# MLP activation: the squared ReLU and its high/low operand split shared between the scalar and vector engines

A Trainium2 kernel in raw Bass, reviewed for correctness before it was run.

## The reference

~~~python
import jax, jax.numpy as jnp
from jax import lax
import numpy as np
import math
D_MODEL = 1024
BATCH = 1
SEQ = 256
DEPTH = 2
N_HEADS = 8
N_KV_HEADS = 2
HEAD_DIM = 64
ATTN_WIDTH = N_HEADS * HEAD_DIM
KV_WIDTH = N_KV_HEADS * HEAD_DIM
WINDOW = 128
ROT_DIM = HEAD_DIM // 4
ROPE_THETA = 500000.0
HGRN_HEADS = 4
HGRN_HEAD_DIM = 128
HGRN_WIDTH = HGRN_HEADS * HGRN_HEAD_DIM
CHUNK = 64
NORM_EPS = 1e-6
MASK_VALUE = -1e30
SPLITS = (ATTN_WIDTH, KV_WIDTH, KV_WIDTH, ATTN_WIDTH,
          HGRN_WIDTH, HGRN_WIDTH, HGRN_WIDTH, HGRN_WIDTH,
          D_MODEL, D_MODEL)
IN_WIDTH = 2 * ATTN_WIDTH + 2 * KV_WIDTH + 4 * HGRN_WIDTH + 2 * D_MODEL
def rms_norm(x, w):
    xf = x.astype(jnp.float32)
    y = xf * lax.rsqrt(jnp.mean(xf * xf, axis=-1, keepdims=True) + NORM_EPS)
    return (y * w.astype(jnp.float32)).astype(x.dtype)
def partial_rope(x, positions):
    half = ROT_DIM // 2
    inv_freq = jnp.power(ROPE_THETA, -jnp.arange(half, dtype=jnp.float32) * (2.0 / ROT_DIM))
    ang = positions.astype(jnp.float32)[..., None] * inv_freq
    cos = jnp.cos(ang)[:, :, None, :]
    sin = jnp.sin(ang)[:, :, None, :]
    xr = x[..., :ROT_DIM].astype(jnp.float32)
    x1, x2 = xr[..., :half], xr[..., half:]
    rot = jnp.concatenate([x1 * cos - x2 * sin, x2 * cos + x1 * sin], axis=-1)
    return jnp.concatenate([rot.astype(x.dtype), x[..., ROT_DIM:]], axis=-1)
def sliding_window_attention(q, k, v, sinks):
    B, T = q.shape[0], q.shape[1]
    nb = T // WINDOW
    G = N_HEADS // N_KV_HEADS
    qb = q.astype(jnp.float32).reshape(B, nb, WINDOW, N_KV_HEADS, G, HEAD_DIM) * (HEAD_DIM ** -0.5)
    def band(a):
        a = a.astype(jnp.float32).reshape(B, nb, WINDOW, N_KV_HEADS, HEAD_DIM)
        prev = jnp.pad(a[:, :-1], ((0, 0), (1, 0), (0, 0), (0, 0), (0, 0)))
        return jnp.concatenate([prev, a], axis=2)
    kb, vb = band(k), band(v)
    blk = jnp.arange(nb)[:, None]
    qpos = blk * WINDOW + jnp.arange(WINDOW)[None, :]
    kpos = (blk - 1) * WINDOW + jnp.arange(2 * WINDOW)[None, :]
    delta = qpos[:, :, None] - kpos[:, None, :]
    mask = (delta >= 0) & (delta < WINDOW) & (kpos[:, None, :] >= 0)
    s = jnp.einsum('bnqhgd,bnkhd->bhgnqk', qb, kb)
    s = jnp.where(mask, s, MASK_VALUE)
    sink = sinks.astype(jnp.float32).reshape(N_KV_HEADS, G)[None, :, :, None, None, None]
    m = jnp.maximum(jnp.max(s, axis=-1, keepdims=True), sink)
    p = jnp.exp(s - m)
    p = p / (jnp.sum(p, axis=-1, keepdims=True) + jnp.exp(sink - m))
    o = jnp.einsum('bhgnqk,bnkhd->bnqhgd', p, vb)
    return o.reshape(B, T, ATTN_WIDTH)
def hgrn2_recurrence(q, k, v, logf):
    B, T, H, Dk = q.shape
    Dv = v.shape[-1]
    n = T // CHUNK
    def chunks(a):
        return a.reshape(B, n, CHUNK, H, a.shape[-1]).transpose(1, 0, 3, 2, 4)
    causal = jnp.tril(jnp.ones((CHUNK, CHUNK), dtype=bool))[:, :, None]
    def step(S, blk):
        qc, kc, vc, gc = blk
        G = jnp.cumsum(gc, axis=-2)
        diff = G[:, :, :, None, :] - G[:, :, None, :, :]
        decay = jnp.exp(jnp.where(causal, diff, MASK_VALUE))
        scores = jnp.einsum('bhtd,bhsd,bhtsd->bhts', qc, kc, decay)
        o = (jnp.einsum('bhts,bhsv->bhtv', scores, vc)
             + jnp.einsum('bhtd,bhdv->bhtv', qc * jnp.exp(G), S))
        G_end = G[:, :, -1:, :]
        S = (S * jnp.exp(G_end)[:, :, 0, :, None]
             + jnp.einsum('bhsd,bhsv->bhdv', kc * jnp.exp(G_end - G), vc))
        return S, o
    S0 = jnp.zeros((B, H, Dk, Dv), jnp.float32)
    _, o = lax.scan(step, S0, (chunks(q), chunks(k), chunks(v), chunks(logf)))
    return o.transpose(1, 0, 3, 2, 4).reshape(B, T, H, Dv)
def first_inputs(seed: int = 0) -> dict:
    key = jax.random.key(seed)
    ks = jax.random.split(key, 12)
    f32 = jnp.float32
    x = jax.random.normal(ks[0], (BATCH, SEQ, D_MODEL), f32)
    offsets = jax.random.randint(ks[1], (BATCH, 1), 0, 1024, dtype=jnp.int32)
    positions = (jnp.arange(SEQ, dtype=jnp.int32)[None, :] + offsets).astype(jnp.int32)
    norm_w = 1.0 + 0.02 * jax.random.normal(ks[2], (DEPTH, D_MODEL), f32)
    w_in = jax.random.normal(ks[3], (DEPTH, D_MODEL, IN_WIDTH), f32) * D_MODEL ** -0.5
    attn_sinks = 0.5 * jax.random.normal(ks[4], (DEPTH, N_HEADS), f32)
    hgrn_norm_w = 1.0 + 0.02 * jax.random.normal(ks[5], (DEPTH, HGRN_HEAD_DIM), f32)
    w_up_attn = jax.random.normal(ks[6], (DEPTH, ATTN_WIDTH, D_MODEL), f32) * ATTN_WIDTH ** -0.5
    w_up_hgrn = jax.random.normal(ks[7], (DEPTH, HGRN_WIDTH, D_MODEL), f32) * HGRN_WIDTH ** -0.5
    w_out = jax.random.normal(ks[8], (DEPTH, D_MODEL, D_MODEL), f32) * D_MODEL ** -0.5
    lb_logits = 0.1 * jax.random.normal(ks[9], (DEPTH, HGRN_WIDTH), f32)
    final_norm_w = 1.0 + 0.02 * jax.random.normal(ks[10], (D_MODEL,), f32)
    return {'x': x, 'positions': positions, 'norm_w': norm_w, 'w_in': w_in,
            'attn_sinks': attn_sinks, 'hgrn_norm_w': hgrn_norm_w, 'w_up_attn': w_up_attn,
            'w_up_hgrn': w_up_hgrn, 'w_out': w_out, 'lb_logits': lb_logits,
            'final_norm_w': final_norm_w}
def first_block(x, positions, norm_w, w_in, attn_sinks, hgrn_norm_w, w_up_attn, w_up_hgrn,
              w_out, lb_logits, final_norm_w):
    B, T, _ = x.shape
    split_points = [int(s) for s in np.cumsum(SPLITS)[:-1]]
    lb_soft = jax.nn.softmax(lb_logits.astype(jnp.float32), axis=0)
    lb_all = jnp.cumsum(lb_soft, axis=0) - lb_soft[0]
    for layer in range(DEPTH):
        h = rms_norm(x, norm_w[layer])
        proj = h @ w_in[layer]
        (q, k, v, z_attn, q_h, f_h, i_h, g_h, gate_attn, gate_hgrn) = jnp.split(proj, split_points, axis=-1)
        q = partial_rope(q.reshape(B, T, N_HEADS, HEAD_DIM), positions)
        k = partial_rope(k.reshape(B, T, N_KV_HEADS, HEAD_DIM), positions)
        v = v.reshape(B, T, N_KV_HEADS, HEAD_DIM)
        a = sliding_window_attention(q, k, v, attn_sinks[layer]).astype(x.dtype) * jax.nn.silu(z_attn)
        lb = lb_all[layer]
        fx = f_h.astype(jnp.float32)
        logf = jnp.log(lb + (1.0 - lb) * jax.nn.sigmoid(fx))
        kin = (1.0 - lb) * jax.nn.sigmoid(-fx)
        qin = jax.nn.silu(q_h.astype(jnp.float32))
        heads = lambda t: t.reshape(B, T, HGRN_HEADS, HGRN_HEAD_DIM)
        o = hgrn2_recurrence(heads(qin), heads(kin), heads(i_h.astype(jnp.float32)), heads(logf))
        o = o * lax.rsqrt(jnp.mean(o * o, axis=-1, keepdims=True) + NORM_EPS) * hgrn_norm_w[layer].astype(jnp.float32)
        b = o.reshape(B, T, HGRN_WIDTH).astype(x.dtype) * jax.nn.silu(g_h)
        merged = (jax.nn.sigmoid(gate_attn) * (a @ w_up_attn[layer])
                  + jax.nn.sigmoid(gate_hgrn) * (b @ w_up_hgrn[layer]))
        x = x + merged @ w_out[layer]
    return rms_norm(x, final_norm_w)
N_MIXERS = 2
N_A = (DEPTH + 1) // 2
N_B = DEPTH // 2
A_HEADS = 16
A_QK_DIM = 64
A_V_DIM = 64
A_KV_RANK = 256
IDX_HEADS = 8
IDX_DIM = 64
TOPK_MAX = 256
A_SPLITS = [A_HEADS * A_QK_DIM,
            A_HEADS * A_QK_DIM + A_KV_RANK,
            A_HEADS * A_QK_DIM + A_KV_RANK + IDX_HEADS * IDX_DIM,
            A_HEADS * A_QK_DIM + A_KV_RANK + IDX_HEADS * IDX_DIM + IDX_DIM]
A_IN = A_SPLITS[-1] + IDX_HEADS
B_HEADS = 8
B_HEAD_DIM = 64
B_QK = 2 * B_HEADS * B_HEAD_DIM
B_IN = 3 * B_QK
REL_BUCKETS = 32
REL_MAX_DIST = 128
BIAS_HEADS = A_HEADS
D_FF = 4 * D_MODEL
Q_BLOCK = 128
LN_EPS = 1e-5
NEG = -1e30
DN_ALPHA = (2 * DEPTH) ** 0.25
DN_BETA = (8 * DEPTH) ** -0.25
def _layer_norm(x, g, b):
    xf = x.astype(jnp.float32)
    mu = jnp.mean(xf, -1, keepdims=True)
    var = jnp.mean(jnp.square(xf - mu), -1, keepdims=True)
    return ((xf - mu) * lax.rsqrt(var + LN_EPS)).astype(x.dtype) * g + b
def _rms_norm(x, g):
    xf = x.astype(jnp.float32)
    return (xf * lax.rsqrt(jnp.mean(xf * xf, -1, keepdims=True) + LN_EPS)).astype(x.dtype) * g
def _rel_bucket(dist):
    n = jnp.maximum(dist, 0)
    max_exact = REL_BUCKETS // 2
    nf = jnp.maximum(n, 1).astype(jnp.float32)
    large = max_exact + (jnp.log(nf / max_exact) / math.log(REL_MAX_DIST / max_exact)
                         * (REL_BUCKETS - max_exact)).astype(jnp.int32)
    large = jnp.minimum(large, REL_BUCKETS - 1)
    return jnp.where(n < max_exact, n, large)
def _to_blocks(a):
    B, S = a.shape[:2]
    return jnp.moveaxis(a.reshape(B, S // Q_BLOCK, Q_BLOCK, *a.shape[2:]), 1, 0)
def _from_blocks(a):
    nb, B, Q = a.shape[:3]
    return jnp.moveaxis(a, 0, 1).reshape(B, nb * Q, *a.shape[3:])
def _dsa_mixer(h, w_in, kv_norm, w_uk, w_uv, w_o, rel_bias):
    B, S, _ = h.shape
    topk = min(TOPK_MAX, S // 4)
    proj = h @ w_in
    q, ckv, iq, ik, iw = jnp.split(proj, A_SPLITS, axis=-1)
    q = q.reshape(B, S, A_HEADS, A_QK_DIM)
    ckv = _rms_norm(ckv, kv_norm)
    iq = iq.reshape(B, S, IDX_HEADS, IDX_DIM)
    iw = iw * (IDX_HEADS ** -0.5 * IDX_DIM ** -0.5)
    pos = jnp.arange(S, dtype=jnp.int32)
    def block(args):
        qb, iqb, iwb, tpos = args
        idx_logits = jnp.einsum('bqhd,bsd->bhqs', iqb, ik).astype(jnp.float32)
        score = jnp.einsum('bhqs,bqh->bqs', jax.nn.relu(idx_logits), iwb.astype(jnp.float32))
        causal = pos[None, :] <= tpos[:, None]
        score = jnp.where(causal[None], score, -jnp.inf)
        _, sel = lax.top_k(score, topk)
        valid = sel <= tpos[None, :, None]
        kv_sel = jax.vmap(lambda cb, ib: cb[ib])(ckv, sel)
        q_lat = jnp.einsum('bqhd,hdr->bqhr', qb, w_uk) * (A_QK_DIM ** -0.5)
        logits = jnp.einsum('bqhr,bqkr->bhqk', q_lat, kv_sel).astype(jnp.float32)
        bias = rel_bias[_rel_bucket(tpos[None, :, None] - sel)]
        logits = logits + jnp.transpose(bias, (0, 3, 1, 2))
        logits = jnp.where(valid[:, None], logits, NEG)
        p = jax.nn.softmax(logits, axis=-1).astype(h.dtype)
        o_lat = jnp.einsum('bhqk,bqkr->bqhr', p, kv_sel)
        return jnp.einsum('bqhr,hrd->bqhd', o_lat, w_uv)
    o = lax.map(block, (_to_blocks(q), _to_blocks(iq), _to_blocks(iw),
                        pos.reshape(S // Q_BLOCK, Q_BLOCK)))
    o = _from_blocks(o)
    return o.reshape(B, S, A_HEADS * A_V_DIM) @ w_o
def _diff_mixer(h, w_in, lam, subln_g, w_o, rel_bias, layer_idx):
    B, S, _ = h.shape
    lam_init = 0.8 - 0.6 * math.exp(-0.3 * layer_idx)
    proj = h @ w_in
    q, k, v = jnp.split(proj, 3, axis=-1)
    q = q.reshape(B, S, B_HEADS, 2, B_HEAD_DIM) * (B_HEAD_DIM ** -0.5)
    k = k.reshape(B, S, B_HEADS, 2, B_HEAD_DIM)
    v = v.reshape(B, S, B_HEADS, 2 * B_HEAD_DIM)
    lam_f = lam.astype(jnp.float32)
    lam_full = (jnp.exp(jnp.sum(lam_f[0] * lam_f[1])) - jnp.exp(jnp.sum(lam_f[2] * lam_f[3]))
                + lam_init)
    pos = jnp.arange(S, dtype=jnp.int32)
    def block(args):
        qb, tpos = args
        logits = jnp.einsum('bqhmd,bshmd->bhmqs', qb, k).astype(jnp.float32)
        bias = rel_bias[_rel_bucket(tpos[:, None] - pos[None, :])]
        bias = jnp.transpose(bias.reshape(Q_BLOCK, S, B_HEADS, 2), (2, 3, 0, 1))
        causal = pos[None, :] <= tpos[:, None]
        logits = jnp.where(causal, logits + bias, NEG)
        p = jax.nn.softmax(logits, axis=-1)
        a = p[:, :, 0] - lam_full * p[:, :, 1]
        return jnp.einsum('bhqs,bshe->bqhe', a.astype(h.dtype), v)
    o = _from_blocks(lax.map(block, (_to_blocks(q), pos.reshape(S // Q_BLOCK, Q_BLOCK))))
    o = _rms_norm(o, subln_g) * (1.0 - lam_init)
    return o.reshape(B, S, B_HEADS * 2 * B_HEAD_DIM) @ w_o
def _sqrelu_mlp(h, w1, w2):
    return jnp.square(jax.nn.relu(h @ w1)) @ w2
def second_inputs(seed: int = 0) -> dict:
    key = jax.random.key(seed)
    ks = jax.random.split(key, 20)
    nrm = lambda k, shape, s: jax.random.normal(k, shape, jnp.float32) * s
    D = D_MODEL
    b_w_in = nrm(ks[10], (N_B, D, B_IN), D ** -0.5)
    b_w_in = b_w_in.at[..., 2 * B_QK:].multiply(DN_BETA)
    return {
        'x': nrm(ks[0], (BATCH, SEQ, D), 1.0),
        'c': nrm(ks[1], (BATCH, D), 1.0),
        'rel_bias': nrm(ks[2], (REL_BUCKETS, BIAS_HEADS), 0.5),
        'ada_w': nrm(ks[3], (DEPTH, D, 6 * D), 0.1 * D ** -0.5),
        'ada_b': nrm(ks[4], (DEPTH, 6 * D), 0.01),
        'ln_g': 1.0 + nrm(ks[5], (DEPTH, 2, D), 0.02),
        'ln_b': nrm(ks[6], (DEPTH, 2, D), 0.02),
        'a_w_in': nrm(ks[7], (N_A, D, A_IN), D ** -0.5),
        'a_kv_norm': 1.0 + nrm(ks[8], (N_A, A_KV_RANK), 0.02),
        'a_w_uk': nrm(ks[9], (N_A, A_HEADS, A_QK_DIM, A_KV_RANK), A_KV_RANK ** -0.5),
        'a_w_uv': nrm(ks[11], (N_A, A_HEADS, A_KV_RANK, A_V_DIM), DN_BETA * A_KV_RANK ** -0.5),
        'a_w_o': nrm(ks[12], (N_A, A_HEADS * A_V_DIM, D), DN_BETA * (A_HEADS * A_V_DIM) ** -0.5),
        'b_w_in': b_w_in,
        'b_lambda': nrm(ks[13], (N_B, 4, B_HEAD_DIM), 0.1),
        'b_subln': 1.0 + nrm(ks[14], (N_B, 2 * B_HEAD_DIM), 0.02),
        'b_w_o': nrm(ks[15], (N_B, B_QK, D), DN_BETA * B_QK ** -0.5),
        'mlp_w1': nrm(ks[16], (DEPTH, D, D_FF), D ** -0.5),
        'mlp_w2': nrm(ks[17], (DEPTH, D_FF, D), DN_BETA * D_FF ** -0.5),
    }
def second_block(x, c, rel_bias, ada_w, ada_b, ln_g, ln_b,
              a_w_in, a_kv_norm, a_w_uk, a_w_uv, a_w_o,
              b_w_in, b_lambda, b_subln, b_w_o,
              mlp_w1, mlp_w2):
    mod = jnp.einsum('bd,lde->lbe', jax.nn.silu(c), ada_w) + ada_b[:, None]
    for i in range(DEPTH):
        sh_t, sc_t, g_t, sh_c, sc_c, g_c = [m[:, None] for m in jnp.split(mod[i], 6, axis=-1)]
        h = x * (1.0 + sc_t) + sh_t
        j = i // N_MIXERS
        if i % N_MIXERS == 0:
            y = _dsa_mixer(h, a_w_in[j], a_kv_norm[j], a_w_uk[j], a_w_uv[j], a_w_o[j], rel_bias)
        else:
            y = _diff_mixer(h, b_w_in[j], b_lambda[j], b_subln[j], b_w_o[j], rel_bias, i)
        x = _layer_norm(DN_ALPHA * x + (1.0 + g_t) * y, ln_g[i, 0], ln_b[i, 0])
        h = x * (1.0 + sc_c) + sh_c
        y = _sqrelu_mlp(h, mlp_w1[i], mlp_w2[i])
        x = _layer_norm(DN_ALPHA * x + (1.0 + g_c) * y, ln_g[i, 1], ln_b[i, 1])
    return x
def setup_inputs(seed=0):
    out = dict(first_inputs(seed))
    for name, value in second_inputs(seed + 1).items():
        if name != "x":
            out[name + "_2"] = value
    return out
def reference(
    x, positions, norm_w, w_in, attn_sinks, hgrn_norm_w, w_up_attn, w_up_hgrn, w_out, lb_logits,
    final_norm_w, c_2, rel_bias_2, ada_w_2, ada_b_2, ln_g_2, ln_b_2, a_w_in_2, a_kv_norm_2,
    a_w_uk_2, a_w_uv_2, a_w_o_2, b_w_in_2, b_lambda_2, b_subln_2, b_w_o_2, mlp_w1_2, mlp_w2_2,
):
    x = first_block(
        x, positions, norm_w, w_in, attn_sinks, hgrn_norm_w, w_up_attn, w_up_hgrn, w_out,
        lb_logits, final_norm_w,
    )
    return second_block(
        x, c_2, rel_bias_2, ada_w_2, ada_b_2, ln_g_2, ln_b_2, a_w_in_2, a_kv_norm_2, a_w_uk_2,
        a_w_uv_2, a_w_o_2, b_w_in_2, b_lambda_2, b_subln_2, b_w_o_2, mlp_w1_2, mlp_w2_2,
    )
_drawn_inputs = setup_inputs
def setup_inputs(seed=0):
    import zlib
    import numpy as np
    out = dict(_drawn_inputs(seed))
    spreads = {}
    factors = {'norm_w': 3.656,
     'attn_sinks': 8.0,
     'hgrn_norm_w': 5.477,
     'lb_logits': 8.0,
     'ada_b_2': 3.616,
     'a_kv_norm_2': 8.0,
     'b_subln_2': 8.0}
    for name, (base, spread) in spreads.items():
        noise = np.random.default_rng([zlib.crc32(name.encode()), seed]).standard_normal(out[name].shape)
        drawn = base * np.exp(spread * noise) if base else spread * noise
        out[name] = __import__('jax').numpy.asarray(drawn.astype(out[name].dtype))
    for name, factor in factors.items():
        out[name] = (out[name] * factor).astype(out[name].dtype)
    return out
~~~

## The kernel before

This version passed the check below.

Parts that the change does not touch are left out, as marked.

~~~python
from contextlib import ExitStack
import numpy as np
import concourse.bass as bass
from concourse import mybir
ALU = mybir.AluOpType
ACT = mybir.ActivationFunctionType
AX = mybir.AxisListType
F32 = mybir.dt.float32
F32R = mybir.dt.float32r
I32 = mybir.dt.int32
P = 128
T = 256
NT = T // P
D = 1024
KT = D // P
HD = 64
HALF = 512
EPS = 1e-6
LN_EPS = 1e-5
NEG = -1e30
LOWEST = -3e38
TOPK = 64
ALPHA = 4 ** 0.25
LAM_INIT = 0.8 - 0.6 * float(np.exp(-0.3))
RING = 4
PARTS = 3
NBUCKET = 32
DIST = 3 * P - 1
ROPE_HALF = 8
QUAD = 4
LEVELS = 8
CHUNK = 64
ARENA = 65
TURN = float(2 * np.pi)
TURN_PARTS = [6.28125, 0.0019350051879882812, 3.0199159819567e-07]
ROUNDER = 1.5 * 2.0 ** 23
SIN_MAX = 3.1415925
ADA = [(0, m) for m in range(12)] + [(1, m) for m in range(12)]
ADA_LEVELS = (2, 6)
# ... lines 40 to 48 left out
def build_program(nc, I, out):
    with ExitStack() as ctx:
        def sb(name, shape, dt=F32):
            return ctx.enter_context(nc.sbuf_tensor(name, shape, dt))
        sems = {}
        def S(name):
            if name not in sems:
                sems[name] = ctx.enter_context(nc.semaphore(name))
            return sems[name]
        lin_ps = ctx.enter_context(nc.psum_tensor("lin_ps", [P, 4, HALF], F32))
        tmp_ps = ctx.enter_context(nc.psum_tensor("tmp_ps", [P, 4, HALF], F32))
# ... lines 60 to 64 left out
        hTlo = sb("hTlo", [P, KT, T], F32R)
        hbhi = sb("hbhi", [P, 2, QUAD, T], F32R)
        hblo = sb("hblo", [P, 2, QUAD, T], F32R)
        ident = sb("ident", [P, P])
# ... lines 69 to 103 left out
        scratch = nc.dram_tensor("relvec_dram", (16, DIST), F32).ap()
# ... lines 105 to 118 left out
        G = at(10.5, 4, T)
# ... lines 120 to 141 left out
        pT_second = [at(7.75, QUAD * T), at(8.75, QUAD * T)]
        hidden = [at(6, QUAD, T), at(7, QUAD, T)]
        osq = at(6, NT, D)
        iwk, ckv = hs[:, :, T:2 * T], hs[:, :, 2 * T:3 * T]
        done = {}
        turn_tmp, turn_lin = {}, {}
        units, halves, halves_at = [], [], {}
        ada_units = []
        count = {}
        def bump(name, n=1):
            count[name] = count.get(name, 0) + n
            return count[name]
        def read_of(name):
            if name in turn_tmp:
                n = turn_tmp[name]
# ... lines 157 to 164 left out
        def _(pe):
# ... lines 166 to 201 left out
            def finished(name, event):
                done[name] = event
                halves_at[name] = count.get("half_used", 0), (count.get("w_used", 0), 2 * len(ada_units))
            def wait_read(*names):
                for name in names:
                    pe.wait_ge(*read_of(name))
            rest = []
            def operand_ready(first, second):
# ... lines 210 to 304 left out
            def attention(name, quads, q, k, v, vw, per, ocols, bufs, fills=None, lag=1, half=None):
                def scores(n):
                    i, g = quads[n]
                    W = P * (i + 1)
# ... lines 309 to 359 left out
            for L in range(2):
                w = I["w_in"][L]
                pe.wait_ge(S("f_scaled"), L + 1)
                feature_major(f"f{L}hT", hs)
                operand_ready(read_of(f"f{L}hT0"), read_of(f"f{L}hT1"))
                linear_feat(f"f{L}f", w, F0, hT)
                linear_feat(f"f{L}qh", w, QH0, hT)
# ... lines 367 to 445 left out
            def project(name, w):
                feature_major(f"{name}oT", hs)
                operand_ready(read_of(f"{name}oT0"), read_of(f"{name}oT1"))
                for c in range(2):
                    linear_tok(f"{name}y{c}", w, c * HALF, HALF, hT)
                    if name == "s0" and c == 0:
                        ada_end()
            def mlp(name, w1, w2, chunks):
# ... lines 454 to 456 left out
                for g in range(groups + 1):
# ... lines 458 to 461 left out
                    if g >= 1:
                        pe.wait_ge(S(f"{name}act"), g)
                        b = (g - 1) % 2
                        for c in range(2):
                            for r, hi, lo in take_halves(HALF, (slice(0, HALF), win(w2, c * HALF, HALF, 4 * (g - 1)))):
                                for k in range(2):
                                    for i in range(NT):
                                        mm = product_tok(ys[c][:, i, :], (hbhi[:, b], hblo[:, b]), r + k, i,
                                                         hi[:, k, :], lo[:, k, :], g == 1 and r + k == 0,
                                                         g == groups and r + k == 3)
                                half_used(mm, f"{name}y{c}", f"{name}hb{g - 1}")
                    if 1 < g <= min(chunks + 1, 7):
                        ada_end()
# ... lines 475 to 497 left out
            for i in range(NT):
                for g in range(2):
                    W = P * (i + 1)
# ... lines 501 to 568 left out
            mlp("s3", I["mlp_w1_2"][1], I["mlp_w2_2"][1], 2)
        def full_tmp_of(eng, name):
            eng.wait_ge(*done[name])
            n = turn_tmp[name]
            return tmp_ps[:, 2 * (n % 2):2 * (n % 2) + 2, :]
        def full_lin_of(eng, name):
            eng.wait_ge(*done[name])
            half = turn_lin[name][0]
            return lin_ps[:, 2 * half:2 * half + 2, :]
        def read(ins, name):
            ins.then_inc(read_of(name)[0], 1)
        def flat(v):
            return v.rearrange("p a b -> p (a b)")
# ... lines 582 to 634 left out
        def _(act):
# ... lines 636 to 664 left out
            def high_parts(end, plain):
                for n in range(formed[0], min(end, len(halves))):
# ... lines 667 to 671 left out
                    if n >= PARTS:
                        act.wait_ge(S("half_used"), n - PARTS + 1)
                    act.copy(whi[:, n % PARTS, :, 0:width], ring[:, u % RING, 2 * h:2 * h + 2, 0:width]
                             ).then_inc(S("high_formed"), 1)
                    formed[0] = n + 1
            def ahead(name):
                high_parts(halves_at[name][0] + PARTS, halves_at[name][1])
            def full_tmp(name):
                ahead(name)
                return full_tmp_of(act, name)
            def full_lin(name):
                ahead(name)
                return full_lin_of(act, name)
            def high_of(name, k0, cols=None):
                ps = flat(full_tmp(name))
                if cols is None:
                    ins = act.copy(flat(hThi[:, k0:k0 + 4, :]), ps)
                elif isinstance(cols, list):
                    for k, col in enumerate(cols):
# ... lines 691 to 714 left out
            def attention(name, quads, per, bufs, sink=False, evacuate={}, lag=1):
                Pq, pT = bufs
                for n in range(len(quads) + lag):
# ... lines 718 to 724 left out
                    if n >= lag:
                        m = n - lag
                        ps = full_tmp(f"{name}p{m}")
                        if m >= 2:
                            act.wait_ge(*done[f"{name}pv{m - 2}"])
                        w = per * (quads[m][0] + 1) * P
                        read(act.copy(pT[m % 2][:, 0:w], flat(ps)[:, 0:w]), f"{name}p{m}")
            act.wait_ge(S("relT_ones"), 1)
            act.dma_start(relT[0:NBUCKET, :], I["rel_bias_2"]).then_inc(S("rel_landed"), 16)
            act.dma_start(onehot, I["onehot"]).then_inc(S("rel_landed"), 16)
            act.dma_start(lnp[:, 0, :], I["final_norm_w"].partition_broadcast(P)).then_inc(S("lnp_landed"), 32)
            act.wait_ge(*read_of("cols"))
            act.activation(csil[:], colA[:, 120:128], ACT.Silu).then_inc(S("csil"), 1)
            act.wait_ge(S("angles"), 1)
# ... lines 739 to 742 left out
            act.activation(lams[:, 0:2], lams[:, 0:2], ACT.Exp).then_inc(S("lam_exp"), 1)
            act.wait_ge(*read_of("relvec"))
            act.dma_start(scratch, relvec).then_inc(S("scratch_written"), 16)
            for L in range(2):
# ... lines 747 to 750 left out
                else:
                    squares("f1", read_of("f0out1"), "f0out1")
                rough_rsqrt(f"f{L}", st[:, 1, :, 0], st[:, 2, :, 0])
                for h in range(2):
                    high_of(f"f{L}hT{h}", 4 * h, [colA[:, 8 * L + k:8 * L + k + 1] for k in range(4 * h, 4 * h + 4)])
                ahead(f"f{L}f")
                act.wait_ge(*read_of(f"f{L}f"))
                act.activation(gate_p[:], gate_min[:], ACT.Exp)
                act.activation(gate_n[:], gate_max[:], ACT.Exp, scale=-1.0).then_inc(S("f_pn"), 1)
                act.wait_ge(S("f_sum"), L + 1)
                ins = act.activation(gate_lnsum[:], gate_lnsum[:], ACT.Ln)
                if L == 1:
                    ins = act.activation(gate_p[:], gate_p[:], ACT.Ln)
                ins.then_inc(S("f_ln"), 1)
                act.wait_ge(S("f_kexp"), L + 1)
                act.activation(kin[:], gate_max[:], ACT.Exp, scale=-1.0).then_inc(S("f_kin"), 1)
                ps = full_lin(f"f{L}qh")
                read(act.activation(flat(qin), flat(ps), ACT.Silu), f"f{L}qh")
                ps = full_lin(f"f{L}kv")
                read(act.copy(qkv[:, :, K0:K0 + 256], ps[:, :, 0:256]), f"f{L}kv")
                ps = full_lin(f"f{L}q")
                read(act.mul(qkv[:, :, 0:HALF], ps, HD ** -0.5), f"f{L}q")
                for lv in range(1, LEVELS + 1):
                    if lv >= 3:
                        ahead(f"f{L}lv{lv - 2}")
                    act.wait_ge(S("level_diff"), LEVELS * L + lv)
                    act.activation(decay[lv % 2][:], decay[lv % 2][:], ACT.Exp).then_inc(S("level_exp"), 1)
                    if lv % 2 == 0:
                        if lv == LEVELS and L == 0:
                            act.wait_ge(S("scratch_written"), 16)
                        c, dst, func = {2: ("i", vh, ACT.Copy), 4: ("z", zs, ACT.Silu), 6: ("g", zg, ACT.Silu),
                                        8: ("ga0", ga[:, :, 0:HALF], ACT.Sigmoid)}[lv]
                        ps = full_lin(f"f{L}{c}")
                        read(act.activation(dst[:] if c != "ga0" else dst, ps, func), f"f{L}{c}")
                name = f"f{L}lv{LEVELS}"
                ps = full_tmp(name)
                read(act.copy(flat(cross), flat(ps)[:, 0:HALF]), name)
                ps = full_tmp(f"f{L}qT")
                act.wait_ge(S("level_ready"), (LEVELS + 1) * (L + 1))
                read(act.copy(flat(qTa), flat(ps)), f"f{L}qT")
                ps = full_lin(f"f{L}ho")
                act.activation(hs[:, :, 0:HALF], ps, ACT.Square).then_inc(S("f_hsq"), 1)
                rough_rsqrt(f"f{L}h", st[:, 1], st[:, 2])
                def gate(name, dst):
                    ps = full_lin(name)
                    read(act.activation(dst, ps, ACT.Sigmoid), name)
                attention(f"f{L}a", [(i, g) for i in range(NT) for g in range(2)], QUAD,
                          (Pq_first, pT_first), True,
                          {0: lambda: gate(f"f{L}ga1", ga[:, :, HALF:D]),
                           3: lambda: gate(f"f{L}gh0", gh[:, :, 0:HALF]),
                           4: lambda: gate(f"f{L}gh1", gh[:, :, HALF:D])})
                high_of(f"f{L}bT0", 4, colB[:, 3 + L:4 + L])
                high_of(f"f{L}aT0", 0)
                for h in range(2):
                    high_of(f"f{L}mT{h}", 4 - 4 * h)
            squares("n", read_of("f1out1"), "f1out1")
            act.wait_ge(S("scratch_written"), 16)
            act.dma_start(Mbias, bass.AP(scratch.tensor, 0, [[1, P], [DIST, 16], [1, T]])).then_inc(S("Mbias"), 16)
            rough_rsqrt("n", st[:, 1, :, 0], st[:, 2, :, 0])
            def mixed(name, layer, j):
                for h in range(2):
                    ps = flat(full_tmp(f"{name}hT{h}"))
                    if name == "s0":
                        act.wait_ge(*read_of("ada0_3"))
                    else:
                        act.wait_ge(S("folded"), 2 * layer + j)
                    for k in range(4):
                        kk = 4 * h + k
                        ins = act.activation(flat(hs)[:, kk * T:(kk + 1) * T], ps[:, k * T:(k + 1) * T], ACT.Identity,
                                             bias=modc[:, layer, 2 * j, kk:kk + 1],
                                             scale=modc[:, layer, 2 * j + 1, kk:kk + 1])
                    read(ins, f"{name}hT{h}")
            def norm_weights(n):
                if n:
                    act.wait_ge(S("affine"), n)
                for k, v in enumerate((I["ln_g_2"], I["ln_b_2"])):
                    act.dma_start(lnp[:, k, :], v[n // 2, n % 2].partition_broadcast(P)
                                  ).then_inc(S("lnp_landed"), 16)
            def mlp(name, layer):
                mixed(name, layer, 1)
                for g in range(8):
                    if g == 1:
                        norm_weights(2 * layer + 1)
                        if layer == 0:
                            gate_bias(1, 0)
                    ps = full_tmp(f"{name}u{g}")
                    if g >= 2:
                        act.wait_ge(S(f"{name}act"), g - 1)
                    read(act.activation(flat(hidden[g % 2]), flat(ps), ACT.Relu), f"{name}u{g}")
                rough_rsqrt(f"{name}ln", mv[:, :, 1], st[:, 2, :, 0], f"{name}y1")
            mixed("s0", 0, 0)
            norm_weights(0)
            ps = full_tmp("s0ik")
            read(act.copy(ikT[:], ps[:, 0, 0:T]), "s0ik")
            ps = full_lin("s0misc")
            act.copy(ckv[:], ps[:, :, 0:T]).then_inc(S("s0ckv"), 1)
            read(act.mul(iw[:], ps[:, :, T:T + 8], 8 ** -0.5 * HD ** -0.5), "s0misc")
            act.wait_ge(S("s0ckv"), 1)
            for i in range(NT):
                ins = act.activation(hs[:, i, 0:T], ckv[:, i, :], ACT.Square, accum_out=st[:, 0, i, 0:1])
            ins.then_inc(S("s0css"), 1)
            rough_rsqrt("s0c", st[:, 1, :, 0], st[:, 2, :, 0])
            ps = full_lin("s0iq")
            read(act.copy(flat(iqT), flat(ps)), "s0iq")
            for i in range(NT):
                for g in range(2):
                    n = 2 * i + g
                    W = P * (i + 1)
                    ps = full_tmp(f"s0idx{i}{g}")
                    if n >= 2:
                        act.wait_ge(S("s0idx_used"), n - 1)
                    for a in range(2):
                        ins = act.activation(Pq_second[n % 2][:, 2 * a:2 * a + 2, 0:W],
                                             ps[:, a, 0:2 * W].rearrange("p (j w) -> p j w", j=2), ACT.Relu)
                    read(ins, f"s0idx{i}{g}")
                if i == 0:
                    ps = full_lin("s0q0")
                    read(act.mul(flat(qT[:, 0:4, :]), flat(ps), HD ** -0.5), "s0q0")
            ps = full_lin("s0q1")
            read(act.mul(flat(qT[:, 4:8, :]), flat(ps), HD ** -0.5), "s0q1")
            for r in range(2):
                ps = full_tmp(f"s0wuk{r}")
                read(act.copy(wukT[:, r, :], flat(ps)), f"s0wuk{r}")
            for i in range(NT):
                ps = full_lin(f"s0v{i}")
                read(act.copy(vv[:, i, :], flat(ps)), f"s0v{i}")
            for h in range(2):
                ps = full_tmp(f"s0k{h}")
                read(act.copy(flat(kT[:, 4 * h:4 * h + 4, :]), flat(ps)), f"s0k{h}")
            quads = [(i, g) for i in range(NT) for g in range(4)]
            attention("s0", quads, QUAD, (Pq_second, pT_second))
            for h in range(2):
                high_of(f"s0oT{h}", 4 * h)
            rough_rsqrt("s0ln", mv[:, :, 1], st[:, 2, :, 0], "s0y1")
            mlp("s1", 0)
            mixed("s2", 1, 0)
            for n in range(2):
                for part, dst, scale in (("q", qT, HD ** -0.5), ("k", kT, 1.0)):
                    ps = full_lin(f"s2{part}{n}")
                    read(act.mul(flat(dst[:, 4 * n:4 * n + 4, :]), flat(ps), scale), f"s2{part}{n}")
                if n == 0:
                    norm_weights(2)
                    gate_bias(1, 1)
            for n in range(2):
                ps = full_lin(f"s2v{n}")
                read(act.copy(vv[:, :, n * HALF:(n + 1) * HALF], ps), f"s2v{n}")
            def heads_norm(i):
                ps = full_lin(f"s2o{i}")
                act.activation(osq[:, i, :], flat(ps), ACT.Square).then_inc(S("s2osq"), 1)
                rough_rsqrt(f"s2h{i}", st[:, 1, i, :], st[:, 2, i, :])
            attention("s2", quads, 2, (Pq_second, pT_second), evacuate={8: lambda: heads_norm(0)}, lag=2)
            heads_norm(1)
            for h in range(2):
                high_of(f"s2oT{h}", 4 * h, lams[:, 4:5])
            rough_rsqrt("s2ln", mv[:, :, 1], st[:, 2, :, 0], "s2y1")
            mlp("s3", 1)
        @block.vector
        def _(dve):
            def step(ins):
                ins.then_inc(S("dve_step"), 1)
                dve.wait_ge(S("dve_step"), bump("dve_step"))
            def rsqrt(name, v, y, w):
                dve.wait_ge(S(f"{name}rough"), 1)
                step(dve.tensor_tensor(w, y, y, ALU.mult))
                step(dve.tensor_tensor(w, w, v, ALU.mult))
                step(dve.tensor_scalar(w, w, -0.5, 1.5, ALU.mult, ALU.add))
                step(dve.tensor_tensor(y, y, w, ALU.mult))
            def variance(name, ss, v, n, eps):
                dve.wait_ge(S(f"{name}ss"), 1)
                dve.tensor_scalar(v, ss, 1.0 / n, eps, ALU.mult, ALU.add).then_inc(S(f"{name}var"), 1)
            def low_of(name, k0, cols=None):
                ps = flat(full_tmp_of(dve, name))
                dve.wait_ge(S("operand_high"), bump("operand_low"))
                hi, lo = hThi[:].bitcast(F32), hTlo
# ... lines 925 to 941 left out
            dve.tensor_tensor(levelmask[:, 1:, :], levelge[:, 1:LEVELS, :], levelge[:, 2:, :], ALU.subtract
                              ).then_inc(S("levels_both"), 1)
            ps = full_tmp_of(dve, "cols")
            dve.tensor_copy(colA[:], ps[:, 0, 0:P])
            read(dve.tensor_copy(colB[:], ps[:, 0, P:P + 5 + 8 * KT]), "cols")
            ps = full_tmp_of(dve, "relvec")
            read(dve.tensor_copy(relvec, ps[0:16, 0, 0:DIST]), "relvec")
            dve.wait_ge(S("small_landed"), 16 * 10)
# ... lines 950 to 1005 left out
            def ada_end(n=None):
# ... lines 1007 to 1009 left out
                name = f"ada{layer}_{m}"
                ps = full_tmp_of(dve, name)
                if section in (2, 5):
                    g = gmod[:, section // 4, half * HALF:(half + 1) * HALF]
# ... lines 1014 to 1024 left out
            def softmax(name, n, quads, mask, Pq):
                i, g = quads[n]
                W = P * (i + 1)
                ps = full_tmp_of(dve, f"{name}s{n}")
                if n >= 2:
                    dve.wait_ge(*done[f"{name}p{n - 2}"])
                buf = Pq[n % 2]
                for a in range(2):
# ... lines 1033 to 1035 left out
                read(ins, f"{name}s{n}")
                dve.wait_ge(*read_of(f"{name}s{n}"))
                return buf[:, :, 0:W]
            def maximum(name, n, g, scores, sink=None):
# ... lines 1040 to 1049 left out
            for L in range(2):
# ... lines 1051 to 1084 left out
                (ada_step if L else ada_start)()
                dve.wait_ge(*read_of(f"f{L}qh"))
                dve.nop().then_inc(S("level_ready"), 1)
                def differences(lv):
                    buf = decay[lv % 2]
                    if lv >= 3:
                        dve.wait_ge(*done[f"f{L}lv{lv - 2}"])
                    if lv < LEVELS:
                        b = 2 ** (lv - 1)
# ... lines 1094 to 1119 left out
                def gather(lv):
                    ps = flat(full_tmp_of(dve, f"f{L}lv{lv}"))
                    if lv == 0:
                        dve.wait_ge(S("levels"), 1)
                    else:
                        dve.wait_ge(*read_of(f"f{L}lv{lv - 1}"))
                    read(dve.copy_predicated(scor[:], levelmask[:, lv, :].bitcast(I32).unsqueeze(1).broadcast_to([P, 8, P]),
                                             ps.rearrange("p (n t) -> p n t", n=8)), f"f{L}lv{lv}")
                def rotate():
                    dve.wait_ge(*read_of(f"f{L}kv"))
                    dve.wait_ge(*read_of(f"f{L}q"))
                    dve.wait_ge(S("trig"), 1)
                    for i in range(NT):
# ... lines 1133 to 1146 left out
                for lv in range(1, LEVELS + 1):
# ... lines 1148 to 1153 left out
                    if lv == 5:
                        rotate()
                ps = full_tmp_of(dve, f"f{L}kT")
                read(dve.tensor_copy(flat(kTd), flat(ps)[:, 0:2 * T]), f"f{L}kT")
                dve.wait_ge(S("f_hsq"), L + 1)
# ... lines 1159 to 1169 left out
                read(ins, f"f{L}ho")
                dve.wait_ge(*read_of(f"f{L}ho"))
                dve.wait_ge(*read_of(f"f{L}g"))
                dve.tensor_tensor(hs[:, :, HALF:D], hs[:, :, HALF:D], zg[:], ALU.mult).then_inc(S("f_b"), 1)
                quads = [(i, g) for i in range(NT) for g in range(2)]
# ... lines 1175 to 1194 left out
                dve.wait_ge(S(f"{name}prob"), 4)
                dve.wait_ge(*done[f"{name}o1"])
                ps = full_lin_of(dve, f"{name}o0")
                for i in range(NT):
# ... lines 1199 to 1201 left out
                read(ins, f"{name}o0")
                dve.wait_ge(*read_of(f"{name}o0"))
                dve.wait_ge(*read_of(f"f{L}z"))
                dve.tensor_tensor(hs[:, :, 0:HALF], hs[:, :, 0:HALF], zs[:], ALU.mult).then_inc(S("f_a"), 1)
                ada_step()
                low_of(f"f{L}aT0", 0)
                dve.wait_ge(*read_of(f"f{L}gh0"))
                dve.wait_ge(*read_of(f"f{L}gh1"))
                for c in range(2):
                    ps = full_lin_of(dve, f"f{L}uh{c}")
                    cols = slice(c * HALF, (c + 1) * HALF)
                    read(dve.tensor_tensor(gh[:, :, cols], ps, gh[:, :, cols], ALU.mult), f"f{L}uh{c}")
                for c in range(2):
                    cols = slice(c * HALF, (c + 1) * HALF)
                    ps = full_lin_of(dve, f"f{L}ua{c}")
                    read(dve.tensor_tensor(hs[:, :, cols], ps, ga[:, :, cols], ALU.mult), f"f{L}ua{c}")
                    dve.wait_ge(*read_of(f"f{L}ua{c}"))
                    dve.wait_ge(*read_of(f"f{L}uh{c}"))
                    dve.tensor_tensor(hs[:, :, cols], hs[:, :, cols], gh[:, :, cols], ALU.add
                                      ).then_inc(S("f_merged"), 1)
                    low_of(f"f{L}mT{c}", 4 - 4 * c)
                ada_step()
                for c in range(2):
                    cols = slice(c * HALF, (c + 1) * HALF)
                    ps = full_lin_of(dve, f"f{L}out{c}")
                    read(dve.tensor_tensor(x[:, :, cols], x[:, :, cols], ps, ALU.add), f"f{L}out{c}")
            variance("n", st[:, 0, :, 0], st[:, 1, :, 0], D, EPS)
            rsqrt("n", st[:, 1, :, 0], st[:, 2, :, 0], st[:, 0, :, 0])
            dve.wait_ge(S("lnp_landed"), 32)
            for i in range(NT):
                ins = dve.scalar_tensor_tensor(x[:, i, :], x[:, i, :], st[:, 2, i, 0:1], lnp[:, 0, :],
                                               ALU.mult, ALU.mult)
            ins.then_inc(S("s0x"), 1)
            def mixed(name):
                for h in range(2):
                    dve.wait_ge(*read_of(f"{name}hT{h}"))
                    whole = flat(hs)[:, 4 * h * T:4 * (h + 1) * T]
                    step(dve.tensor_copy(flat(hThi[:, 4 * h:4 * h + 4, :]), whole))
                    dve.tensor_tensor(flat(hTlo[:, 4 * h:4 * h + 4, :]), whole,
                                      flat(hThi[:, 4 * h:4 * h + 4, :].bitcast(F32)), ALU.subtract
                                      ).then_inc(S("mixed_low"), 1)
            def residual(name, n, after):
                if n < 3:
                    layer, j = (n + 1) // 2, (n + 1) % 2
                    shift, scale = modc[:, layer, 2 * j, :], modc[:, layer, 2 * j + 1, :]
                    g, b = (colB[:, 5 + (4 * v + n) * KT:5 + (4 * v + n + 1) * KT] for v in range(2))
                    for m in range((0, 6)[j], (4, 10)[j]):
                        dve.wait_ge(*read_of(f"ada{layer}_{m}"))
                    step(dve.tensor_tensor(fold[:], b, scale, ALU.mult))
                    step(dve.tensor_tensor(shift, shift, fold[:], ALU.add))
                    dve.tensor_tensor(scale, scale, g, ALU.mult).then_inc(S("folded"), 1)
                for c in range(2):
                    cols = slice(c * HALF, (c + 1) * HALF)
                    ps = full_lin_of(dve, f"{name}y{c}")
                    g = gmod[:, n % 2, cols].unsqueeze(1).broadcast_to([P, NT, HALF])
                    read(dve.tensor_tensor(hs[:, :, cols], ps, g, ALU.mult), f"{name}y{c}")
                    dve.wait_ge(*read_of(f"{name}y{c}"))
                    step(dve.scalar_tensor_tensor(x[:, :, cols], x[:, :, cols], ALPHA, hs[:, :, cols],
                                                  ALU.mult, ALU.add))
                    for i in range(NT):
                        ins = dve.bn_stats(bns[:, i, c, :], x[:, i, cols])
                step(ins)
                for i in range(NT):
                    ins = dve.bn_aggr(mv[:, i, :], bns[:, i, :, :])
                step(ins)
                dve.tensor_scalar(mv[:, :, 1], mv[:, :, 1], LN_EPS, None, ALU.add).then_inc(S(f"{name}lnvar"), 1)
                rsqrt(f"{name}ln", mv[:, :, 1], st[:, 2, :, 0], st[:, 0, :, 0])
                for i in range(NT):
                    ins = dve.tensor_scalar(x[:, i, :], x[:, i, :], mv[:, i, 0:1], st[:, 2, i, 0:1],
                                            ALU.subtract, ALU.mult)
                ins.then_inc(S(f"{after}x"), 1)
                if n == 3:
                    affine(n, after)
            def affine(n, after):
                dve.wait_ge(S(f"{after}x"), 1)
                dve.wait_ge(S("lnp_landed"), 32 * (n + 2))
                if n < 3:
                    dve.wait_ge(*done[f"{after}hT1"])
                for i in range(NT):
                    ins = dve.tensor_tensor(x[:, i, :], x[:, i, :], lnp[:, 0, :], ALU.mult)
                step(ins)
                for i in range(NT):
                    ins = dve.tensor_tensor(x[:, i, :], x[:, i, :], lnp[:, 1, :], ALU.add)
                ins.then_inc(S("affine"), 1)
                dve.wait_ge(S("affine"), n + 1)
            def mlp(name, n, after, chunks):
                mixed(name)
                affine(n - 1, name)
                for g in range(8):
                    dve.wait_ge(*read_of(f"{name}u{g}"))
                    if g >= 2:
                        dve.wait_ge(*done[f"{name}hb{g - 2}"])
                    h = flat(hidden[g % 2])
                    step(dve.tensor_tensor(h, h, h, ALU.mult))
                    step(dve.tensor_copy(flat(hbhi[:, g % 2]), h))
                    dve.tensor_tensor(flat(hblo[:, g % 2]), h, flat(hbhi[:, g % 2].bitcast(F32)), ALU.subtract
                                      ).then_inc(S(f"{name}act"), 1)
                    if g == 1:
                        ada_start()
                    elif 1 < g <= chunks:
                        ada_step()
                    elif g == chunks + 1:
                        ada_end()
                residual(name, n, after)
            def biased(i, g, a):
                return Mbias[:, 4 * g + a:4 * g + 4:2, 0:P * (i + 1)][:, :, ::-1]
            mixed("s0")
            dve.wait_ge(S("s0css"), 1)
            dve.tensor_scalar(st[:, 1, :, 0], st[:, 0, :, 0], 1.0 / T, LN_EPS, ALU.mult, ALU.add
                              ).then_inc(S("s0cvar"), 1)
            rsqrt("s0c", st[:, 1, :, 0], st[:, 2, :, 0], st[:, 0, :, 0])
            for i in range(NT):
                ins = dve.tensor_scalar(ckv[:, i, :], ckv[:, i, :], st[:, 2, i, 0:1], None, ALU.mult)
            ins.then_inc(S("s0ckvn"), 1)
            for i in range(NT):
                for g in range(2):
                    n = 2 * i + g
                    W = P * (i + 1)
                    dve.wait_ge(*read_of(f"s0idx{i}{g}"))
                    for s in range(QUAD):
                        head = 4 * g + 2 * (s % 2) + s // 2
                        r, v = Pq_second[n % 2][:, s, 0:W], iw[:, i, head:head + 1]
                        if g == 0 and s == 0:
                            ins = dve.tensor_scalar(isc[:, i, 0:W], r, v, None, ALU.mult)
                        else:
                            ins = dve.scalar_tensor_tensor(isc[:, i, 0:W], r, v, isc[:, i, 0:W], ALU.mult, ALU.add)
                        if s < QUAD - 1:
                            step(ins)
                    ins.then_inc(S("s0idx_used"), 1)
                    dve.wait_ge(S("s0idx_used"), n + 1)
            ps = flat(full_tmp_of(dve, "s0ckvT"))
            for r in range(2):
                ins = dve.tensor_scalar(ckvT[:, r, :], ps[:, r * T:(r + 1) * T], colB[:, r:r + 1], None, ALU.mult)
            read(ins, "s0ckvT")
            dve.wait_ge(S("band"), 1)
            for i in range(NT):
                v = isc[:, i, i * P:(i + 1) * P]
                ins = dve.tensor_tensor(v, v, band[:, P:T], ALU.add)
            step(ins)
            for i in range(NT):
                W = P * (i + 1)
                for n in range(TOPK // 8):
                    src = isc if n == 0 else iwk
                    step(dve.max(top8[:], src[:, i, 0:W]))
                    step(dve.match_replace(iwk[:, i, 0:W], top8[:], src[:, i, 0:W], LOWEST))
                step(dve.tensor_tensor(isc[:, i, 0:W], isc[:, i, 0:W], iwk[:, i, 0:W], ALU.is_equal))
                step(dve.tensor_scalar(isc[:, i, 0:W], isc[:, i, 0:W], NEG, None, ALU.mult))
            quads = [(i, g) for i in range(NT) for g in range(4)]
            dve.wait_ge(S("Mbias"), 16)
            def total_s0(n):
                i, g = quads[n]
                dve.wait_ge(S("s0exp"), n + 1)
                dve.reciprocal(by_slot(rden[:, i, 4 * g:4 * g + 4]), slots(qst[:, n, 2, :])
                               ).then_inc(S("s0prob"), 1)
            def scaled_out(i):
                dve.wait_ge(S("s0prob"), 4 * i + 4)
                ps = full_lin_of(dve, f"s0o{i}")
                read(dve.tensor_tensor(hs[:, i, :].rearrange("p (h d) -> p h d", h=16),
                                       flat(ps).rearrange("p (h d) -> p h d", h=16),
                                       rden[:, i, :].unsqueeze(2).broadcast_to([P, 16, HD]), ALU.mult), f"s0o{i}")
            for n, (i, g) in enumerate(quads):
                W = P * (i + 1)
                scores = softmax("s0", n, quads, biased, Pq_second)
                step(dve.tensor_tensor(scores, scores, isc[:, i, 0:W].unsqueeze(1).broadcast_to([P, QUAD, W]), ALU.add))
                maximum("s0", n, g, scores)
                if n >= 1:
                    total_s0(n - 1)
                if n == 6:
                    scaled_out(0)
            total_s0(7)
            scaled_out(1)
            for h in range(2):
                low_of(f"s0oT{h}", 4 * h)
            ada_end()
            residual("s0", 0, "s1")
# ... lines 1377 to 1382 left out
            def combine(n):
                i, g = quads[n]
                W = P * (i + 1)
# ... lines 1386 to 1420 left out
_INS = ["x", "positions", "norm_w", "w_in", "attn_sinks", "hgrn_norm_w", "w_up_attn", "w_up_hgrn", "w_out",
# ... lines 1422 to 1424 left out
def kernel(**inputs):
# ... lines 1426 to 1429 left out
    for name in _INS:
        a = np.ascontiguousarray(inputs[name])
        arrays[f"in_{name}"] = a
        args[name] = nc.dram_tensor(f"in_{name}", a.shape, mybir.dt.from_np(a.dtype), kind="ExternalInput").ap()
    onehot = bucket_onehot()
    arrays["onehot_table"] = onehot
    args["onehot"] = nc.dram_tensor("onehot_table", onehot.shape, F32, kind="ExternalInput").ap()
    out = nc.dram_tensor("out_0", (1, T, D), F32, kind="ExternalOutput").ap()
# ... lines 1438 to 1441 left out
~~~

## The change

In both MLPs the vector engine used to square the rectified hidden group, round it to the high operand and subtract to get the low one, each step waiting on the last. The change moves the rounding copy into `hbhi` to the scalar engine. The vector engine forms the square as the product of the raw PSUM value with its ReLU, so it releases the PSUM turn itself. Two counting semaphores per MLP, `relu` and `hbhi`, pass each group between the engines.

~~~diff
--- before.py
+++ after.py
@@ -835,9 +835,13 @@
                             gate_bias(1, 0)
                     ps = full_tmp(f"{name}u{g}")
                     if g >= 2:
                         act.wait_ge(S(f"{name}act"), g - 1)
-                    read(act.activation(flat(hidden[g % 2]), flat(ps), ACT.Relu), f"{name}u{g}")
+                    act.activation(flat(hidden[g % 2]), flat(ps), ACT.Relu).then_inc(S(f"{name}relu"), 1)
+                    act.wait_ge(*read_of(f"{name}u{g}"))
+                    if g >= 2:
+                        act.wait_ge(*done[f"{name}hb{g - 2}"])
+                    act.copy(flat(hbhi[:, g % 2]), flat(hidden[g % 2])).then_inc(S(f"{name}hbhi"), 1)
                 rough_rsqrt(f"{name}ln", mv[:, :, 1], st[:, 2, :, 0], f"{name}y1")
             mixed("s0", 0, 0)
             norm_weights(0)
             ps = full_tmp("s0ik")
@@ -1287,14 +1291,13 @@
             def mlp(name, n, after, chunks):
                 mixed(name)
                 affine(n - 1, name)
                 for g in range(8):
-                    dve.wait_ge(*read_of(f"{name}u{g}"))
-                    if g >= 2:
-                        dve.wait_ge(*done[f"{name}hb{g - 2}"])
+                    ps = flat(full_tmp_of(dve, f"{name}u{g}"))
                     h = flat(hidden[g % 2])
-                    step(dve.tensor_tensor(h, h, h, ALU.mult))
-                    step(dve.tensor_copy(flat(hbhi[:, g % 2]), h))
+                    dve.wait_ge(S(f"{name}relu"), g + 1)
+                    read(dve.tensor_tensor(h, ps, h, ALU.mult), f"{name}u{g}")
+                    dve.wait_ge(S(f"{name}hbhi"), g + 1)
                     dve.tensor_tensor(flat(hblo[:, g % 2]), h, flat(hbhi[:, g % 2].bitcast(F32)), ALU.subtract
                                       ).then_inc(S(f"{name}act"), 1)
                     if g == 1:
                         ada_start()
~~~

## The check

The check is the build for the chip, then a run in the instruction-level simulator with its race detector on. The run must end, and the outputs must be finite and agree with the reference within bounds. The ways it can end:

A. it passes
B. a data race: two accesses to the same memory (SBUF, PSUM or DRAM) that nothing orders, a PSUM bank conflict among them
C. a semaphore race: a wait that different increments can meet, or an increment or clear that is not ordered with a wait and can change what the wait sees
D. deadlock or hang: instructions wait on each other for ever, whether the build finds the cycle, the simulator stops, or the run times out
E. NaN or inf turns up in an output or on the way
F. wrong values: finite, but they differ from the reference by more than the check allows
G. a read of memory that was never written or still holds another tile's data, or an access out of bounds
H. the build refuses the kernel: no space, an operand or instruction that the hardware rules do not allow, or a check of the builder such as low-precision accumulation
I. the chip stops the program with an error

## The review, before the run

**PSUM turn `u{g}`.** PE writes it and now two engines read it. ACT's Relu reads it after `full_tmp`. DVE reads it after `full_tmp_of` and `dve.wait_ge(S(f"{name}relu"), g + 1)`, so the two reads of the same banks cannot overlap. The release moves to `read(dve.tensor_tensor(h, ps, h, ALU.mult), ...)`. DVE's read follows ACT's, so PE's next write into that half follows both. One increment per turn is kept.

**`hidden[g % 2]`.**
- Relu writes it, the DVE product overwrites it in place, then ACT's copy and DVE's subtract read it.
- Relu to product is ordered by `relu`. Product to copy is ordered by `act.wait_ge(*read_of(f"{name}u{g}"))`.
- The subtract follows the product on the same engine without `step`. However, it waits on `hbhi`, which ACT raises only after the product's completion increment, so the read-after-write is closed.
- Reuse at g+2: Relu waits `act >= g+1`, raised by the subtract of group g, which itself followed the copy of group g.

**`hbhi`.** ACT is now the writer. For g >= 2 it waits `done[hb{g-2}]` (PE's reads) and has already waited `act >= g-1` (DVE's subtract of g-2). For g = 0 and 1 of `s3`, the `s1` readers precede `s1y1`, the residual, and `lnvar`, which ACT waited on. PE reads after `act >= g`, which implies `hbhi >= g`.

**`hblo`.** DVE dropped its own `hb{g-2}` wait. It is inherited through ACT's wait and then `hbhi >= g+1`.

**Semaphore counts.** `relu`, `hbhi` and `act` each rise by 1 per group, 8 in all, against waits of g+1, g+1 and up to 8. The names carry `s1` or `s3`, so nothing carries over. `dve_step` is counted as the code is emitted, so removing two steps per group is harmless. Four more semaphores should fit; the total is not fully visible.

**Deadlock, the place deserving least trust.** ACT also forms the weights' high parts, and it now blocks on DVE within each group.
- Each `hb` uses four weight halves. `ahead(u{g})` reaches three halves past `u{g}`, so the fourth half of `hb{g-1}` is formed only at ACT trip g+1.
- ACT trip g now needs DVE's product g, which needs DVE's adaptive-modulation step at the end of trip g-1.
- That step's result comes from PE's `ada_end` in PE trip g-1, after `hb{g-2}`. The last half of `hb{g-2}` is formed in `ahead(u{g})`, before ACT blocks. PE's `ada_end` also precedes `u{g}`, whose completion ACT has already seen.
- The step also starts the next modulation chunk, whose weights must land in the four-unit ring. Placed anywhere up to the end of PE trip g, those units reuse slots of `u{g}` or earlier units, all already formed. The ring code is not shown, so some doubt stays.
- `ahead(u{g})` sees DVE able to finish trip g-1, exactly as before, because ACT's copy g-1 precedes it.
- The added `done[hb{g-2}]` wait is already met: PE runs `hb{g-2}` in trip g-1, before `u{g}`.
- In trip 0 ACT waits for DVE to pass `mixed` and `affine`. Their needs (`lnp_landed`, `hT1`) were issued earlier.
- In the last trip, DVE's product and subtract of trip 7 need nothing from ACT past its trip 7. The rest of the high parts come from `rough_rsqrt(..., f"{name}y1")`.

**Numerics.** `ps * relu(ps)` equals relu squared; a negative input gives a signed zero. The copy into an F32R tile on ACT is the idiom `high_of` and `high_parts` already use, and the low part subtracts the value actually stored.

**Shapes and operands.** `flat(ps)` and `flat(hidden)` are both [128, 1024] in the same order. The DVE product has one PSUM and one SBUF input, which the Trainium skill's PSUM page allows (at most one tensor input from PSUM). No memory is read that was not written.

Chances: A 0.87, B 0.03, C 0.01, D 0.05, E 0.005, F 0.015, G 0.005, H 0.01, I 0.005.

Forecast: A

## The result

The version passed the check. It also gave the right result on a Trainium2 chip.

## An earlier try

An earlier version of this change was refused by the build:

~~~text
AssertionError: scalar_tensor_tensor: in0 and in1 cannot both be in PSUM; an instruction reads at most one non-scalar input from PSUM (copy one to SBUF first)
  line 1437, in kernel: build_program(nc, args, out)
  line 908, in build_program: @block.vector
  line 1376, in _: mlp("s1", 1, "s2", 7)
  line 1294, in mlp: read(dve.scalar_tensor_tensor(h, ps, 0.0, ps, ALU.max, ALU.mult), f"{name}u{g}")
~~~

From that version to this one:

~~~diff
--- before.py
+++ after.py
@@ -827,19 +827,22 @@
                     act.dma_start(lnp[:, k, :], v[n // 2, n % 2].partition_broadcast(P)
                                   ).then_inc(S("lnp_landed"), 16)
             def mlp(name, layer):
                 mixed(name, layer, 1)
                 for g in range(8):
                     if g == 1:
                         norm_weights(2 * layer + 1)
                         if layer == 0:
                             gate_bias(1, 0)
-                    ahead(f"{name}u{g}")
+                    ps = full_tmp(f"{name}u{g}")
+                    if g >= 2:
+                        act.wait_ge(S(f"{name}act"), g - 1)
+                    act.activation(flat(hidden[g % 2]), flat(ps), ACT.Relu).then_inc(S(f"{name}relu"), 1)
                     act.wait_ge(*read_of(f"{name}u{g}"))
                     if g >= 2:
                         act.wait_ge(*done[f"{name}hb{g - 2}"])
                     act.copy(flat(hbhi[:, g % 2]), flat(hidden[g % 2])).then_inc(S(f"{name}hbhi"), 1)
                 rough_rsqrt(f"{name}ln", mv[:, :, 1], st[:, 2, :, 0], f"{name}y1")
             mixed("s0", 0, 0)
             norm_weights(0)
             ps = full_tmp("s0ik")
             read(act.copy(ikT[:], ps[:, 0, 0:T]), "s0ik")
@@ -1285,19 +1288,20 @@
                     ins = dve.tensor_tensor(x[:, i, :], x[:, i, :], lnp[:, 1, :], ALU.add)
                 ins.then_inc(S("affine"), 1)
                 dve.wait_ge(S("affine"), n + 1)
             def mlp(name, n, after, chunks):
                 mixed(name)
                 affine(n - 1, name)
                 for g in range(8):
                     ps = flat(full_tmp_of(dve, f"{name}u{g}"))
                     h = flat(hidden[g % 2])
-                    read(dve.scalar_tensor_tensor(h, ps, 0.0, ps, ALU.max, ALU.mult), f"{name}u{g}")
+                    dve.wait_ge(S(f"{name}relu"), g + 1)
+                    read(dve.tensor_tensor(h, ps, h, ALU.mult), f"{name}u{g}")
                     dve.wait_ge(S(f"{name}hbhi"), g + 1)
                     dve.tensor_tensor(flat(hblo[:, g % 2]), h, flat(hbhi[:, g % 2].bitcast(F32)), ALU.subtract
                                       ).then_inc(S(f"{name}act"), 1)
                     if g == 1:
                         ada_start()
                     elif 1 < g <= chunks:
                         ada_step()
                     elif g == chunks + 1:
                         ada_end()
~~~

## Which parts matter

Each of these was run through the same check:

- the change without its part at lines 839 to 839 (from `read(act.activation(flat(hidden[g % 2]), flat(ps), ACT.Relu), f"{name}`) of the kernel before: deadlocked ("DeadlockException: Deadlock detected! / simulate(): machine quiescent with 20 timeline(s) still parked — deadlock: /   core 0 I-10229: parked on SemWait { wait: SyncWait { sync_type: semaphore, id: 217, ant_name: Some("s1relu"), wait_mode: sem_ge_imm, wait_value: Some(1), wait_reg: None }, receive_overhead_ns: 7 }")
- the change without its part at lines 1291 to 1296 (from `dve.wait_ge(*read_of(f"{name}u{g}"))`) of the kernel before: deadlocked ("DeadlockException: Deadlock detected! / simulate(): machine quiescent with 63 timeline(s) still parked — deadlock: /   core 0 I-10272: parked on SemWait { wait: SyncWait { sync_type: semaphore, id: 106, ant_name: Some("tmp_read0"), wait_mode: sem_ge_imm, wait_value: Some(48), wait_reg: None }, receive_overhead_ns: 7 }")

## Why

The change passes because every hand-over in the new ACT/DVE exchange has an increment the other engine's wait can meet, in an order without a cycle.

**Within one trip g.** In code order:
- ACT issues Relu with `.then_inc(S(f"{name}relu"), 1)`, waits `act.wait_ge(*read_of(f"{name}u{g}"))`, and then copies with `.then_inc(S(f"{name}hbhi"), 1)`.
- DVE waits `dve.wait_ge(S(f"{name}relu"), g + 1)`, raises the read count with the product, waits `hbhi` at g + 1, and subtracts.

This gives Relu, product, copy, subtract: one writer of `hidden` at a time, and one reader of the PSUM turn at a time. One increment per group meets each wait.

**Both halves are needed.**
- With the old ACT Relu line kept, nothing raises `s1relu`. The run stopped with a wait parked on that semaphore at value 1. In the code shown only DVE waits on it, at its trip 0.
- With the old DVE lines kept, nothing raises the read count of `u{g}`: the new Relu raises only `relu`. New ACT and old DVE both wait on `read_of(f"{name}u{g}")`, and the message shows `tmp_read0` parked at 48.

**Two inputs from PSUM.** The earlier try gave `ps` to `scalar_tensor_tensor` twice, and the build refused it. Per the Trainium skill's PSUM page, the chip would read the second such input as zeros and report no error. The present product takes `ps` from PSUM and `h` from SBUF. That is why the second factor must stand in SBUF; here ACT's Relu still writes it to `hidden`.

**Release of the turn.** DVE now releases each `u{g}`. `tmp_ps` has two halves, chosen by `n % 2`. If a modulation product takes the turn between `u{g}` and `u{g+1}`, then `u{g+1}` reuses the half of `u{g}`. DVE's product g stands at the head of its trip g, before that trip's `ada_step()`, so the release does not depend on later PE work. Placing the product after `ada_step()` would put it behind PE's `ada_end()` of trip g, which follows `hb{g-1}` in PE's order. By the review's count the fourth weight half of `hb{g-1}` is formed only after ACT's copy g, and that copy waits for product g, so this order looks circular (not run).

**Entry to the loop.** ACT's trip 0 now needs DVE past `affine(n - 1, name)`, which waits `lnp_landed` at 32 * (n + 1).
- For `s1` that is 64: 32 from `final_norm_w` plus 32 from `norm_weights(0)`.
- For `s3` it is 128: those 64 plus `norm_weights(1)` and `norm_weights(2)`.

ACT issues all of these before the loop in question. Had `norm_weights(2)` stood at trip 1 of `s3`, ACT at trip 0 would wait for DVE, and DVE for a DMA later in ACT's order (not run).

**Reuse two groups later.** Relu g waits `act` at g - 1, raised by the subtract of g - 2. The copy waits `done[hb{g-2}]` before overwriting `hbhi`. DVE's write of `hblo` inherits that through `hbhi` at g + 1.

**Values.** A negative `ps` times its ReLU gives a signed zero, otherwise the square. The low part subtracts the value actually stored in `hbhi`.

**Not settled.** The two part-runs each remove a whole side of the exchange, not a single wait. Whether the `act` wait or the `hb{g-2}` wait is strictly needed beside the others was not run. The ring and modulation code is partly left out; that it closes no cycle rests on the pass.

## On a chip

This version also gave the right result on a Trainium2 chip, so little is left open beyond other timings of the same program. The Trainium skill's PSUM page says two engines on one bank and quadrant at once collide even when both only read; by the code, the `relu` wait keeps ACT's and DVE's reads of a turn apart whatever the timing.

## The review in hindsight

The forecast was right. The deciding step was the trip-by-trip walk of ACT's new blocking: "ACT trip g now needs DVE's product g", followed back to work already issued, together with matching each of `relu`, `hbhi` and `act` to one increment per group. The line "One increment per turn is kept" names what the second part-run removed, and the point on one PSUM and one SBUF input is the rule on which the earlier try was refused.

There are two gaps, both harmless here. The deadlock part walks the trips of ACT, DVE and PE but does not ask whether PE can stall on a turn that DVE now releases. The position of the product before `ada_step()` answers that. For trip 0 it says only "Their needs (`lnp_landed`, `hT1`) were issued earlier", without the numbers; the counts 64 and 128 could have been read from the code shown. Its remaining doubt over the weight ring was fair, since that code is left out.

## What to carry to other kernels

When the last reader of a buffer moves to another engine, move the release with it and recheck every wait on that release. Both runs here that left one side in its old form deadlocked, because a wait had no increment left to meet it. A vector instruction may take at most one tensor input from PSUM, so a vector product that squares a PSUM value needs its other factor in SBUF. When an engine that also feeds others is made to wait inside a loop, check that what it waits for needs nothing later in its own order.
